# A change to a kernel

A Trainium2 kernel in raw Bass. Each change is traced through the code before it is run; then its result is given, and at the end why.

## The inputs

From the reference program:

~~~python
D_MODEL = 1024
BATCH = 1
SEQ = 512
DEPTH = 2
N_MIXERS = 2
HEAD_DIM = 128
N_MAIN_HEADS = 12
N_MEM_HEADS = 4
N_MEM = 256
INNER = (N_MAIN_HEADS + N_MEM_HEADS) * HEAD_DIM
MAIN_W = N_MAIN_HEADS * HEAD_DIM
MEM_W = N_MEM_HEADS * HEAD_DIM
RET_KEY_DIM = HEAD_DIM // 2
BLOCK_Q = 128
RET_CHUNK = 128
ROPE_BASE = 10000.0
EPS = 1e-6
NEG = -1e30
FOX_IN = 3 * MAIN_W + N_MAIN_HEADS + MEM_W + INNER
RET_IN = 2 * N_MAIN_HEADS * RET_KEY_DIM + MAIN_W + MEM_W + INNER
N_FOX = len(range(0, DEPTH, N_MIXERS))
N_RET = len(range(1, DEPTH, N_MIXERS))
DEPTH_2 = 1
DILATED_PATTERNS = ((128, 1), (512, 4), (2048, 16))
N_GROUPS = len(DILATED_PATTERNS)
HEADS_PER_GROUP = 4
N_HEADS_A = N_GROUPS * HEADS_PER_GROUP
QKV_WIDTH = N_HEADS_A * HEAD_DIM
ATTN_OUT = HEADS_PER_GROUP * HEAD_DIM
CONV_DIM = D_MODEL
CONV_WIDTH = 31
D_FF = 2816
FFN_CONV_WIDTH = 3
N_BUCKETS = 32
MAX_DISTANCE = 2048
IN_WIDTH = 3 * QKV_WIDTH + 2 * CONV_DIM + 2 * D_MODEL
RMS_EPS = 1e-6
LN_EPS = 1e-5
def setup_inputs(seed=0):
    out = dict(first_inputs(seed))
    for name, value in second_inputs(seed + 1).items():
        if name != "x":
            out[name + "_2"] = value
    return out
def setup_inputs(seed=0):
    import zlib
    import numpy as np
    out = dict(_drawn_inputs(seed))
    spreads = {}
    factors = {'mem_norm_g': 8.0, 'b_gate_2': 8.0, 'conv_ln_b_2': 3.381, 'ffn_conv_b_2': 3.38}
    for name, (base, spread) in spreads.items():
        noise = np.random.default_rng([zlib.crc32(name.encode()), seed]).standard_normal(out[name].shape)
        drawn = base * np.exp(spread * noise) if base else spread * noise
        out[name] = __import__('jax').numpy.asarray(drawn.astype(out[name].dtype))
    for name, factor in factors.items():
        out[name] = (out[name] * factor).astype(out[name].dtype)
    return out
~~~

## The kernel

This version passes the check below. Parts that the changes do not touch are left out, as marked.

~~~python
from contextlib import ExitStack
from typing import NamedTuple
import concourse.bass as bass
import numpy as np
from concourse import mybir
F32 = mybir.dt.float32
F32R = mybir.dt.float32r
BF16 = mybir.dt.bfloat16
ALU = mybir.AluOpType
ACT = mybir.ActivationFunctionType
AX = mybir.AxisListType.X
P = 128
S = 512
D = 1024
KC = D // P
NT = S // P
NMEM = 256
MT = NMEM // P
HEADS = 12
# ... lines 20 to 22 left out
INNER = MAIN_W + MEM_W
# ... lines 24 to 29 left out
SCALE = float(P) ** -0.5
GROUPS = 3
# ... lines 32 to 43 left out
TRI = [0, 512, 896, 1152]
# ... lines 45 to 60 left out
    def g(self, i, k):
        return i * self.ng + (self.G + k)
    def bank(self, k, i=0):
        return (i * self.ng + self.G + k) % 2
# ... lines 65 to 86 left out
def build(nc, t, out):
    PH, TOTAL = phases()
    order = list(PH)
    ctx = ExitStack()
    with ctx:
        def sb(name, shape, dt=F32, scope=ctx):
            return scope.enter_context(nc.sbuf_tensor(name, shape, dt))
        def pb(name):
            return ctx.enter_context(nc.psum_tensor(name, [P, 512], F32))
        def sem(name):
            return ctx.enter_context(nc.semaphore(name))
# ... lines 98 to 109 left out
        rms = sb("rms", [P, S])
# ... lines 111 to 117 left out
        x_sums, x_logs, x_roots = small[:, 48:52], small[:, 52:56], small[:, 56:60]
# ... lines 119 to 130 left out
        with ExitStack() as one:
            with ExitStack() as kept:
                values = sb("values", [P, HEADS, S], F32, kept)
            Oh = sb("Oh", [P, INNER // P, S], F32R, one)
            Ol = sb("Ol", [P, INNER // P, S], F32R, one)
            Mh = sb("Mh", [P, KC, NMEM], F32R, one)
            Ml = sb("Ml", [P, KC, NMEM], F32R, one)
            q = sb("q", [P, S], F32, one)
            k = sb("k", [P, S], F32, one)
            vT = sb("vT", [P, S], F32, one)
            with ExitStack() as squared:
# ... lines 142 to 162 stand in the diff
            Ah = sb("Ah", [P, JOINED, S], F32R, two)
            Al = sb("Al", [P, JOINED, S], F32R, two)
            rms1 = sb("rms1", [P, S], F32, two)
            yc = sb("yc", [P, S], F32, two)
            mg, ta, tc = sq, sq2, acc
            with ExitStack() as conv:
                cin = sb("cin", [P, KC, S + CONV - 1], F32, conv)
            with ExitStack() as norm:
# ... lines 171 to 173 left out
            with ExitStack() as dil:
                dq = [sb(f"dq{g}", [P, S], F32, dil) for g in range(GROUPS)]
# ... lines 176 to 200 left out
        proj = [pb(f"proj{i}") for i in range(2)]
        A = [pb(f"A{i}") for i in range(4)]
        PV = pb("PV")
# ... lines 204 to 233 left out
        evac = sem("evac")
        in_x = [sem(f"in_x{part}") for part in range(X_PARTS)]
        in_mem, in_vec, in_const = sem("in_mem"), sem("in_vec"), sem("in_const")
        in_rope, in_bucket, in_c, in_btab = sem("in_rope"), sem("in_bucket"), sem("in_c"), sem("in_btab")
# ... lines 238 to 246 left out
        h_hi, h_ready = sem("h_hi"), sem("h_ready")
        sq_ready, sq2_ready, acc_done = sem("sq_ready"), sem("sq2_ready"), sem("acc_done")
        stats, rms_ready, sq2_scaled, sq2_summed = sem("stats"), sem("rms_ready"), sem("sq2_scaled"), sem("sq2_summed")
# ... lines 250 to 255 stand in the diff
        r_low_made = sem("r_low_made")
        r_swap, r_roped, r_tanh, r_table = (sem(x) for x in ("r_swap", "r_roped", "r_tanh", "r_table"))
        v_summed, v_spread, v_rooted, v_kept = ([sem(x + str(L)) for L in range(2)] for x in ("v_summed", "v_spread", "v_rooted", "v_kept"))
# ... lines 259 to 274 left out
        def since(eng, s, value):
            if not isinstance(value, int) or value > 0:
                eng.wait_ge(s, value)
# ... lines 278 to 304 left out
        def source(name, i, b):
# ... lines 306 to 309 left out
            if name in ("mem0", "mem1"):
                L = int(name[-1])
# ... lines 312 to 338 left out
        def rows_of(name, i, b, ahead):
            n = PH[name].n(i, b) + ahead
            if isinstance(n, int):
                of = next(x for x in reversed(order) if PH[x].B <= n)
# ... lines 343 to 352 left out
        def ret_place(e, j):
            bank, at = ((A[e], 0), (A[2 + e], 0), (PV, 2 * P * e), (A[2 + e], 3 * P))[j]
            return bank[:, at:at + S - j * P]
        ret_sum = (PV, A[0])
        others = (VT, PV, *proj)
        v_banks = ((others, A, others), (A, others, A))
        def by_columns(x):
# ... lines 360 to 365 stand in the diff
            def load(name, i, b, par=0):
                ph = PH[name]
                n, s = ph.n(i, b), ph.slot(par, b)
                w, col, row, rows = source(name, i, b)
                since(sp, w_used, n - (RING - 1))
# ... lines 371 to 389 left out
            sp.dma_start(memin[:], rows_by(t["mem"][0], "(a p) n -> p a n")).then_inc(in_mem, 16)
# ... lines 391 to 439 left out
        def _(pool):
            def split(name, i, b, par=0):
# ... lines 442 to 447 left out
                pool.tensor_tensor(wlo[s][:, 0:r, :], wraw[s][:, 0:r, :], whi[s][:, 0:r, :].bitcast(F32), ALU.subtract).then_inc(w_lo, 1)
            pool.memset(rb[:], 1.0).then_inc(rb_set, 1)
            for n in range(LO_AHEAD):
                pool.wait_ge(w_hi, n + 1)
                pool.tensor_tensor(wlo[n][:], wraw[n][:], whi[n][:].bitcast(F32), ALU.subtract).then_inc(w_lo, 1)
            split("forget", 0, 0)
            def fox_turn(i):
                split("fox", i, 0, i)
                split("fox", i, 1, i)
                if i == 0:
                    split("fox", 0, 2)
                    for b in range(4):
# ... lines 460 to 467 stand in the diff
                    row = c_dram[0:1, :]
                else:
                    pool.wait_ge(maxed, i)
# ... lines 471 to 482 left out
            def ret_turn(i):
                for e in range(2):
                    since(pool, r_decayed, 2 * i + (e - 1))
                    src = t["c_decay"][2 * i + e] if isinstance(i, int) else t["c_decay"][bass.ds(2 * i + e, 1)].rearrange("a p n -> (a p) n")
                    pool.dma_start(decay[e][:], src).then_inc(in_decay[e], 16)
# ... lines 488 to 493 left out
                        for b in range(PH[name].nb):
                            split(name, h * pars + par, b, par)
            fox_turn(0)
# ... lines 497 to 502 stand in the diff
            pool.wait_ge(maxed, HEADS)
            ret_turn(0)
# ... lines 505 to 510 left out
            for g in range(GROUPS):
# ... lines 512 to 552 left out
        def _(act):
            own = Own(act, act_own)
            f = act.activation
            def split(name, i, b, par=0):
# ... lines 557 to 564 left out
                f(whi[s][:, 0:r, :], wraw[s][:, 0:r, :], ACT.Copy).then_inc(w_hi, 1)
# ... lines 566 to 569 left out
            def rms_of(src, dst, k, ready=stats):
# ... lines 571 to 573 left out
                f(dst[:], src[:], ACT.Exp, scale=-0.5).then_inc(rms_ready, 1)
            def first_hi(n):
                act.wait_ge(w_landed[n], 16)
                f(whi[n][:], wraw[n][:], ACT.Copy).then_inc(w_hi, 1)
            def first_h(c):
                act.wait_ge(turned0, 2 + c)
                f(Hh[:, c, :], x_bank[c][:], ACT.Identity, scale=vec[:, V_NORM + c:V_NORM + c + 1]).then_inc(h_hi, 1)
# ... lines 581 to 594 left out
            for c in range(X_DVE, KC):
                act.wait_ge(h_ready, c + 1)
                f(X[:, c, :], x_bank[c][:], ACT.Copy).then_inc(x_done, 1)
# ... lines 598 to 607 left out
            f(x_roots, x_logs, ACT.Exp, scale=-0.5).then_inc(x_rooted, 1)
# ... lines 609 to 623 left out
            def mem_high(c):
                act.wait_ge(mem_turned, c + 1)
                f(Mh[:, c, :], A[c % 4][:, 0:NMEM], ACT.Identity, scale=vec[:, V_MEM + c:V_MEM + c + 1]).then_inc(mem_hi, 1)
            def exps(u, widths, at):
                act.wait_ge(maxed, u + 1)
                for i in range(NT):
                    to = probs[:, at[i]:at[i] + widths[i]]
                    f(to, to if widths is FOXW else A[i][:, 0:widths[i]], ACT.Exp, bias=negmax[:, i:i + 1],
                      accum_out=rowsum[:, i:i + 1]).then_inc(exped, 1)
            def copy_probsT(u, kind):
# ... lines 634 to 640 stand in the diff
                ins.then_inc(probs_out, 1)
            def z_and_v(name, i, u):
                act.wait_ge(evac, PH[name].g(i, 2 if name == "fox" else 3) + 1)
                f(ztanh[:], z[0][:], ACT.Tanh, scale=0.5).then_inc(z_tanh, 1)
                if name == "fox":
                    return
                act.wait_ge(v_turned, u - HEADS + 1)
# ... lines 648 to 653 stand in the diff
                if name == "fox":
# ... lines 655 to 662 stand in the diff
                if before == "fox":
                    exps(u - 1, FOXW, FOXAT)
                elif before == "mem":
                    exps(u - 1, MEMW, MEMAT)
                split(name, i, 1)
                if before == "mem":
                    copy_probsT(u - 1, before)
                split(name, i, 2)
                if before == "fox":
                    copy_probsT(u - 1, before)
                split(name, i, 3)
                z_and_v(name, i, u)
            def ret_square(r, e):
# ... lines 676 to 679 left out
                f(r_high[e][:], osq[e][:], ACT.Copy).then_inc(r_ob, 1)
# ... lines 681 to 687 left out
            def ret_tanh(i, e):
                act.wait_ge(evac, PH["ret"].g(i, 2 + e) + 1)
                since(act, r_table, i * 2 + e)
                f(ztanh[:], z[e][:], ACT.Tanh, scale=0.5).then_inc(r_tanh, 1)
            def ret_swap(i, b):
                ph = PH["ret"]
                act.wait_ge(w_used, ph.n(i, b) + 1)
                src = proj[ph.bank(b)]
                for a in range(4):
                    ins = f(swapped[32 * a:32 * a + 32, :], src[32 * (a ^ 1):32 * (a ^ 1) + 32, :], ACT.Copy)
                ins.then_inc(r_swap, 1)
            def keep_values(L, group):
                for j in range(NT):
                    if j < NT - 1:
# ... lines 702 to 708 stand in the diff
                    if b in (4, 8):
                        keep_values(L, b // 4 - 1)
                    split("val" + str(L), 0, b)
# ... lines 712 to 717 stand in the diff
                ret_square(i * 2 + 1, 1)
                ret_tanh(i, 1)
                ret_rms(i * 2, 0)
                ret_rms(i * 2 + 1, 1)
            def ret_turn(i):
# ... lines 723 to 725 left out
                since(act, r_roped, i * 2)
# ... lines 727 to 733 left out
            def wo_step(name, i, kk):
                ph = PH[name]
                L = int(name[-1])
# ... lines 737 to 746 left out
                f(hc, xc, ACT.Identity, scale=col(V_NORM + 8 if L == 0 else V_FINALPRE)).then_inc(h_hi, 1)
# ... lines 748 to 780 left out
            act.wait_ge(v_kept[1], 8)
# ... lines 782 to 812 left out
            def d_store(h, lay):
                act.wait_ge(d_exped, 2 * h + lay + 1)
                to = (stats_by_tile, stats_by_residue)[lay](h, lay)
                act.dma_start(to, dstat[:, 16 * lay:16 * lay + 8], allow_slow_non_contiguous=True).then_inc(d_stored, 16)
            def d_load(h, lay):
                act.wait_ge(d_stored, 16 * (2 * h + (2 if lay == 0 else 1)))
                of = (stats_by_tile, stats_by_residue)[lay](h, 1 - lay)
                act.dma_start(dstat[:, 16 * lay + 8:16 * lay + 16], of, allow_slow_non_contiguous=True).then_inc(d_came, 16)
# ... lines 821 to 829 left out
            def d_copy(h, x, bank):
                act.wait_ge(d_turned, 4 * h + x + 1)
                at, w = PART[x]
                f(dST[:, at:at + w], A[bank][:, 0:w], ACT.Copy).then_inc(d_out, 1)
            def d_result(h):
                act.wait_ge(d_pv, h + 1)
                f(Ah[:, h, :], PV[:], ACT.Copy).then_inc(d_hi, 1)
            def d_vtok(h, g):
                act.wait_ge(d_vturned, GROUPS * h + g + 1)
                f(dv[g][:].rearrange("p a b -> p (a b)"), VT[:], ACT.Copy).then_inc(d_v, 1)
            def layer_norm(b):
# ... lines 841 to 857 left out
                if 6 <= b < 10:
                    for c in (2 * b - 12, 2 * b - 11):
                        act.wait_ge(l_gated, c + 1)
                        f(Ch[:, c, :], C[:, c, :], ACT.Copy, scale=0.5).then_inc(l_hi, 1)
# ... lines 862 to 897 left out
            def mix_hi(i):
                act.wait_ge(m_mixed, i + 1)
                apart(act, act_turn)
                f(Gh[:, i, :] if isinstance(i, int) else Gh[:, bass.ds(i, 1), :].rearrange("p a n -> p (a n)"),
                  mixed[:], ACT.Copy, scale=0.5).then_inc(m_hi, 1)
# ... lines 903 to 936 left out
            f(sq2[:], proj[PH["out"].bank(1)][:], ACT.Square).then_inc(sq_last, 1)
            act.sem_inc(sq_ready, 1)
            rms_of(VT, VT, 4)
            def up_high(c):
                act.wait_ge(x_done, KC + c + 1)
                f(Hh[:, c, :], A[c % 4][:], ACT.Identity, scale=vec[:, V_FPRE + c:V_FPRE + c + 1]).then_inc(h_hi, 1)
            def up_keep(c):
# ... lines 944 to 947 left out
                f(X[:, c, :], A[c % 4][:], ACT.Copy).then_inc(x_kept, 1)
# ... lines 949 to 961 left out
            def up_last(i):
                act.wait_ge(u_f, i + 1)
                apart(act, act_turn)
                f(Fh[:, i, :] if isinstance(i, int) else Fh[:, bass.ds(i, 1), :].rearrange("p a n -> p (a n)"),
                  ff[:], ACT.Copy).then_inc(u_hi, 1)
            def keep_rows(k):
                act.wait_ge(o_turned, k + 1)
                f(xtok[:, k % NT, k // NT * S:(k // NT + 1) * S], VT[:], ACT.Copy).then_inc(o_act, 1)
            def up_turn(i, before, par):
                ph = PH["up"]
                for b, (src, dst) in enumerate(((ug, A[par]), (uv, A[2 + par]))):
# ... lines 973 to 978 left out
                    f(dst[:], src[:, FFC - 1:FFC - 1 + S], ACT.Identity, scale=taps_of(i, 2, b), bias=taps_of(i, 3, b)).then_inc(u_conv0, 1)
# ... lines 980 to 1008 left out
        def _(dve):
            own = Own(dve, dve_own)
            tt, ts, stt = dve.tensor_tensor, dve.tensor_scalar, dve.scalar_tensor_tensor
# ... lines 1012 to 1018 left out
            dve.tensor_copy(vec[:, 0:16], PV[:, 0:16]).then_inc(taken0, 1)
# ... lines 1020 to 1022 left out
            def first_low(c):
                dve.wait_ge(h_hi, c + 1)
                stt(Hl[:, c, :], x_bank[c][:], vec[:, V_NORM + c:V_NORM + c + 1], Hh[:, c, :].bitcast(F32),
                    ALU.mult, ALU.subtract).then_inc(h_ready, 1)
# ... lines 1027 to 1034 left out
            dve.tensor_copy(f_x, proj[PH["forget"].bank(0)][0:HEADS, :]).then_inc(evac, 1)
            dve.wait_ge(x_rooted, 1)
            tt(sq[:].rearrange("p (a b) -> p a b", a=NT), ident[:].unsqueeze(1).broadcast_to([P, NT, P]),
               x_roots.unsqueeze(2).broadcast_to([P, NT, P]), ALU.mult).then_inc(x_diag, 1)
            dve.wait_ge(x_spread, 1)
            ts(rms[:], A[3][:], float(D), None, ALU.mult).then_inc(rms_ready, 1)
# ... lines 1041 to 1043 left out
            stt(q[:], proj[fox.bank(0)][:], SCALE, rms[:], ALU.mult, ALU.mult).then_inc(evac, 1)
# ... lines 1045 to 1059 left out
            tt(k[:], proj[fox.bank(1)][:], rms[:], ALU.mult).then_inc(evac, 1)
# ... lines 1061 to 1069 left out
            ts(dwT[:, 0:KC * CONV], PV[:, 0:KC * CONV], 0.5, None, ALU.mult)
            dve.tensor_copy(ffT[:], PV[:, 256:256 + 8 * FC]).then_inc(taken0, 1)
            dve.wait_ge(f_act, 2)
            tt(f_a, f_a, f_x, ALU.subtract).then_inc(f_step, 1)
            dve.wait_ge(f_step, 3)
            dve.tensor_tensor_scan(f_b, f_one, f_a, 0.0, ALU.mult, ALU.add).then_inc(c_ready, 1)
            def mem_low(c):
                dve.wait_ge(mem_hi, c + 1)
                stt(Ml[:, c, :], A[c % 4][:, 0:NMEM], vec[:, V_MEM + c:V_MEM + c + 1], Mh[:, c, :].bitcast(F32),
                    ALU.mult, ALU.subtract).then_inc(mem_lo, 1)
            arrived("fox", 0, 2)
            tt(z[0][:], proj[fox.bank(2)][:], rms[:], ALU.mult).then_inc(evac, 1)
# ... lines 1082 to 1087 stand in the diff
                for i in range(NT):
                    dve.wait_ge(scores, u * 4 + (i + 1))
                    if widths is FOXW:
# ... lines 1091 to 1114 left out
            def gate_of(u):
                dve.wait_ge(z_tanh, u + 1)
                stt(gate[0][:], ztanh[:], 1.0, z[0][:], ALU.add, ALU.mult).then_inc(gated, 1)
            def head_out(u, head, last=False):
                dve.wait_ge(pv_done, u + 1)
                dve.wait_ge(gated, u + 1)
                stt(ob[0][:], PV[:], 0.5, gate[0][:], ALU.mult, ALU.mult).then_inc(o_done, 1)
# ... lines 1122 to 1129 left out
            def softmax_turn(name, i, u, before, head):
                ph = PH[name]
                late = name == "mem0" and before == "fox"
                if before in ("fox", "mem"):
                    softmax(u - 1, *((FOXW, FOXAT) if before == "fox" else (MEMW, MEMAT)))
                    gate_of(u - 1)
                if before == "ret":
                    ret_low(HEADS - 2, 0)
                    ret_low(HEADS - 1, 1)
                    ret_gate(HEADS // 2 - 1, 1)
                    dve.wait_ge(r_table, HEADS)
# ... lines 1141 to 1149 stand in the diff
                    return
                stt(qm, proj[ph.bank(0)][:], SCALE, rms[:], ALU.mult, ALU.mult).then_inc(evac, 1)
                if before == "ret":
                    ret_out(HEADS - 1, 1)
                arrived(name, i, 1)
                dve.tensor_copy(km, proj[ph.bank(1)][:, 0:NMEM]).then_inc(evac, 1)
                arrived(name, i, 2)
# ... lines 1157 to 1162 stand in the diff
                    head_out(u - 1, head)
            def ret_decay(r, e, pair):
                dve.wait_ge(r_scores, pair + 1)
                dve.wait_ge(in_decay[e], pair * 16 + 16)
                since(dve, r_pv, r - 1)
                for j in range(NT):
                    ins = tt(decayed[e][:, TRI[j]:TRI[j] + S - j * P], ret_place(e, j), decay[e][:, 0:S - j * P], ALU.mult)
                ins.then_inc(r_decayed, 1)
            def ret_out(r, e):
                dve.wait_ge(r_rms, r + 1)
                dve.wait_ge(r_table, r + 1)
                own.mark(stt(gate[e][:], gate[e][:], 0.5, A[2 + e][:], ALU.mult, ALU.mult))
# ... lines 1175 to 1179 left out
                tt(ch(Ol, r), ret_sum[e][:], ch(Oh, r).bitcast(F32), ALU.subtract).then_inc(r_out, 1)
            def ret_low(r, e):
                dve.wait_ge(r_ob, r + 1)
                tt(r_low[e][:], osq[e][:], r_high[e][:].bitcast(F32), ALU.subtract).then_inc(r_low_made, 1)
            def ret_gate(i, e):
                dve.wait_ge(r_tanh, i * 2 + (e + 1))
                stt(gate[e][:], ztanh[:], 1.0, z[e][:], ALU.add, ALU.mult).then_inc(r_table, 1)
            def rope(i, b, dst):
# ... lines 1188 to 1190 left out
                tt(dst[:], proj[ph.bank(b)][:], rcos[:], ALU.mult).then_inc(evac, 1)
# ... lines 1192 to 1195 left out
            def ret_turn(i):
# ... lines 1197 to 1207 left out
                tt(z[0][:], proj[ph.bank(2)][:], rms[:], ALU.mult).then_inc(evac, 1)
# ... lines 1209 to 1213 left out
                tt(z[1][:], proj[ph.bank(3)][:], rms[:], ALU.mult).then_inc(evac, 1)
            def wo_step(name, i, kk):
                ph = PH[name]
                L = int(name[-1])
# ... lines 1218 to 1223 left out
                tt(ch(X, c), ch(X, c), proj[ph.bank(kk)][:], ALU.add).then_inc(evac, 1)
                dve.wait_ge(h_hi, c + (KC * (L + 1) + 1))
                stt(ch(Hl, c), ch(X, c), col(V_NORM + 8 if L == 0 else V_FINALPRE), ch(Hh, c).bitcast(F32),
                    ALU.mult, ALU.subtract).then_inc(h_ready, 1)
                dve.wait_ge(sq_ready, c + (KC * L + 1))
# ... lines 1229 to 1237 left out
                else:
                    dve.wait_ge(acc_done, c + KC * L)
# ... lines 1240 to 1258 left out
            dve.wait_ge(in_rope, 32)
# ... lines 1260 to 1282 left out
            tt(rms[:], rms[:], A[0][:], ALU.mult).then_inc(sq2_scaled, 1)
# ... lines 1284 to 1308 left out
            for c in range(KC):
# ... lines 1310 to 1312 left out
                tt(cval, banks[0][:], rms[:], ALU.mult).then_inc(evac, 1)
# ... lines 1314 to 1316 left out
                tt(cgate, banks[1][:], rms[:], ALU.mult).then_inc(evac, 1)
# ... lines 1318 to 1321 left out
                stt(cin[:, c, CONV - 1:], ctanh, 1.0, cval, ALU.add, ALU.mult).then_inc(g_in, 1)
                dve.wait_ge(g_in, c + 1)
            def d_soft(h, lay):
                dve.wait_ge(in_btab, 16 * GROUPS)
# ... lines 1326 to 1355 left out
            def d_result(h):
                dve.wait_ge(d_hi, h + 1)
                tt(Al[:, h, :], PV[:], Ah[:, h, :].bitcast(F32), ALU.subtract).then_inc(d_lo, 1)
            def layer_norm(b):
                if b == 2:
                    dve.wait_ge(l_mean, 1)
                    for c in range(KC):
                        tt(C[:, c, :], C[:, c, :], A[3][:], ALU.subtract).then_inc(l_centred, 1)
# ... lines 1364 to 1367 left out
                if 6 <= b < 10:
                    for c in (2 * b - 12, 2 * b - 11):
                        dve.wait_ge(l_tanh, c + 1)
                        stt(C[:, c, :], squares[:, c, :], 1.0, C[:, c, :], ALU.add, ALU.mult).then_inc(l_gated, 1)
                if 7 <= b:
                    for c in (2 * b - 14, 2 * b - 13):
                        dve.wait_ge(l_hi, c + 1)
                        stt(Cl[:, c, :], C[:, c, :], 0.5, Ch[:, c, :].bitcast(F32), ALU.mult, ALU.subtract).then_inc(l_lo, 1)
            ph = PH["dil"]
            last = JOINED - 1
            for h in range(JOINED):
                for b in range(9):
# ... lines 1380 to 1382 left out
                    src, scale = proj[ph.bank(nb)][:], rms[:]
                    if g:
                        src, scale = residues(src), residues(scale)
# ... lines 1386 to 1419 left out
            def mix_conv(i):
                arrived("mix", i, 2)
                dve.wait_ge(m_tanh, i * 2 + 2)
                stt(yc[:], tc[:], 1.0, proj[PH["mix"].bank(2)][:], ALU.add, ALU.mult).then_inc(evac, 1)
            def mix_sum(i):
                arrived("mix", i, 3)
                stt(ya[:], ta[:], 1.0, proj[PH["mix"].bank(3)][:], ALU.add, ALU.mult).then_inc(evac, 1)
                dve.wait_ge(evac, PH["mix"].g(i, 3) + 1)
                tt(mixed[:], ya[:], yc[:], ALU.add).then_inc(m_mixed, 1)
            def mix_lo(i):
                dve.wait_ge(m_hi, i + 1)
                stt(ch(Gl, i), mixed[:], 0.5, ch(Gh, i).bitcast(F32), ALU.mult, ALU.subtract).then_inc(m_lo, 1)
# ... lines 1432 to 1458 left out
            for c in range(KC):
# ... lines 1460 to 1463 left out
                dve.tensor_copy(Y[:, c, :], proj[PH["out"].bank(b)][:]).then_inc(evac, 1)
# ... lines 1465 to 1467 left out
            def up_scale(c):
                since(dve, x_kept, c - 3)
                stt(A[c % 4][:], Y[:, c, :], vec[:, V_MPOST + c:V_MPOST + c + 1], VT[:], ALU.mult, ALU.mult).then_inc(y_scaled, 1)
# ... lines 1471 to 1473 left out
            def up_low(c):
                dve.wait_ge(h_hi, 3 * KC + c + 1)
                stt(Hl[:, c, :], A[c % 4][:], vec[:, V_FPRE + c:V_FPRE + c + 1], Hh[:, c, :].bitcast(F32),
                    ALU.mult, ALU.subtract).then_inc(h_ready, 1)
# ... lines 1478 to 1492 left out
            def up_f(i, par):
                dve.wait_ge(u_tanh, i + 1)
                stt(ff[:], gelu[:], 1.0, A[2 + par][:], ALU.mult, ALU.mult).then_inc(u_f, 1)
            def up_lo(i):
                dve.wait_ge(u_hi, i + 1)
                tt(ch(Fl, i), ff[:], ch(Fh, i).bitcast(F32), ALU.subtract).then_inc(u_lo, 1)
            def up_turn(i, before, par):
# ... lines 1500 to 1502 left out
                for b, src in enumerate((ug, uv)):
                    arrived("up", i, b)
                    bank = (PV, A[3])[b] if first else proj[ph.bank(b)]
                    tt(src[:, FFC - 1:FFC - 1 + S], bank[:], rms[:], ALU.mult).then_inc(evac, 1)
# ... lines 1507 to 1535 left out
            for i in range(NT):
# ... lines 1537 to 1542 left out
                for h in range(2):
                    y, at = y_bank[i][h][:], slice(h * S, (h + 1) * S)
                    stt(xtok[:, i, at], y, y_roots[:, i:i + 1], xtok[:, i, at], ALU.mult, ALU.add).then_inc(o_dve, 1)
        @block.tensor
        def _(pe):
            mm = pe.matmul
            def products(name, i, b, kk, acts, n=S, first=True, last=True, chunks=KC, each=None, par=0, bank=None, free=None):
                ph = PH[name]
                s = ph.slot(par, b)
                if first:
                    since(pe, evac, ph.g(i, kk) - 1 if free is None else free)
                pe.wait_ge(w_lo, ph.n(i, b) + 1)
                dst = (bank or proj[ph.bank(kk, i if name == "fox" else 0)])[:, 0:n]
                ah, al, base = acts
                for c in range(chunks):
                    if each:
                        each(c)
                    xh, xl = ah[:, base + c, 0:n], al[:, base + c, 0:n]
                    mm(dst, whi[s][:, c, :], xh, start=(first and c == 0), stop=False)
                    mm(dst, whi[s][:, c, :], xl, start=False, stop=False)
                    ins = mm(dst, wlo[s][:, c, :], xh, start=False, stop=(last and c == chunks - 1))
                ins.then_inc(w_used, 1)
            H = (Hh, Hl, 0)
            M = (Mh, Ml, 0)
            pe.wait_ge(in_const, 32)
            pe.transpose(PV[:, 0:16], vrows[0:16, :], ident[0:16, 0:16]).then_inc(turned0, 1)
# ... lines 1569 to 1621 left out
            for c in range(KC):
                pe.transpose(PV[:, c * CONV:(c + 1) * CONV], dwrows[:, c * P:(c + 1) * P], ident[0:CONV, 0:CONV])
            for c in range(4):
                ins = pe.transpose(PV[:, 256 + c * 2 * FC:256 + (c + 1) * 2 * FC], ffrows[:, c, :], ident[0:2 * FC, 0:2 * FC])
            ins.then_inc(turned0, 1)
            def turn_mem(c):
                for a in range(MT):
                    ins = pe.transpose(A[c % 4][:, a * P:(a + 1) * P], memin[:, a, c * P:(c + 1) * P], ident[:])
# ... lines 1630 to 1640 stand in the diff
                for j in range(NT):
                    mm(A[j][:, 0:NMEM], qm[:, j * P:(j + 1) * P], km, start=True, stop=True).then_inc(scores, 1)
            FOXAT = [0, 128, 384, 768]
            def turn_probs(u, kind):
                pe.wait_ge(normed, u + 1)
                if kind == "fox":
                    for j in range(NT):
                        for i in range(j, NT):
                            ins = pe.transpose(A[j][:, (i - j) * P:(i - j + 1) * P],
                                               probs[:, FOXAT[i] + j * P:FOXAT[i] + (j + 1) * P], ident[:])
                else:
                    for j in range(MT):
                        for i in range(NT):
                            ins = pe.transpose(A[j][:, i * P:(i + 1) * P],
# ... lines 1655 to 1668 stand in the diff
                ins.then_inc(pv_done, 1)
            def turn_values(name, i, u):
                pe.wait_ge(evac, PH[name].g(i, 2) + 1)
                since(pe, v_out, u - HEADS)
# ... lines 1673 to 1675 left out
            def softmax_turn(name, i, u, before):
                acts, n = (H, S) if name == "fox" else (M, NMEM)
                late = name == "mem0" and before == "fox"
# ... lines 1679 to 1688 stand in the diff
                    fox_scores(u - 1)
                elif before == "mem":
                    mem_scores(name, i - 1, u - 1)
                if before:
                    products(name, i, 0, 0, H, each=ret_means(HEADS // 2 - 1) if before == "ret" else None)
                    products(name, i, 1, 1, acts, n)
                if before in ("fox", "mem") and not late:
                    turn_probs(u - 1, before)
                products(name, i, 2, 2, acts, n)
                if late:
                    turn_probs(u - 1, before)
                elif before in ("fox", "mem"):
# ... lines 1701 to 1723 left out
            def ret_mean(r, e):
                pe.wait_ge(r_low_made, r + 1)
                mm(A[2 + e][:], mean_r[:], r_high[e][:], start=True, stop=False)
                mm(A[2 + e][:], mean_r[:], r_low[e][:], start=False, stop=True).then_inc(r_ms, 1)
            def ret_means(i):
                return lambda c: (ret_mean(i * 2, 0), ret_mean(i * 2 + 1, 1)) if c == 4 else None
            def ret_turn(i):
# ... lines 1731 to 1733 left out
                pe.wait_ge(v_kept[1], HEADS)
# ... lines 1735 to 1755 left out
            def values_of(L, b, ready=0):
# ... lines 1757 to 1759 left out
                high, low = by_columns(whi[s]), by_columns(wlo[s])
# ... lines 1761 to 1763 left out
                for c, j in parts:
# ... lines 1765 to 1767 left out
                    if L == 0 and (x, j) == (0, NT - 1):
                        pe.wait_ge(evac, PH["fox"].g(0, 2) + 1)
                    mm(y, Hh[:, x, at], high[:, c, :], start=(x == 0), stop=False)
                    mm(y, Hl[:, x, at], high[:, c, :], start=False, stop=False)
                    ins = mm(y, Hh[:, x, at], low[:, c, :], start=False, stop=(x == KC - 1))
                    if x == KC - 1 and j < NT - 1:
                        ins.then_inc(v_summed[L], 1)
                ins.then_inc(w_used, 1)
            pe.wait_ge(taken0, 3)
            pe.wait_ge(b_out, 2)
            pe.wait_ge(evac, PH["fox"].g(0, 1) + 1)
            for b in range(HEADS):
# ... lines 1780 to 1786 stand in the diff
                    pe.wait_ge(rms_ready, 1)
                    for x in range(4):
                        turn_mem(x)
                if b == 1:
# ... lines 1791 to 1797 stand in the diff
            softmax_turn("mem0", 0, HEADS, "fox")
            with pe.Fori(1, MEM_HEADS) as i:
                softmax_turn("mem0", i, i + HEADS, "mem")
# ... lines 1801 to 1804 left out
            pe.wait_ge(probs_out, HEADS + MEM_HEADS)
            pe.wait_ge(o_done, HEADS + MEM_HEADS)
            for b in range(HEADS):
# ... lines 1808 to 1810 left out
                if b == 8:
                    pe.wait_ge(v_kept[1], 4)
# ... lines 1813 to 1820 left out
            pe.wait_ge(v_kept[1], 8)
# ... lines 1822 to 1832 left out
            pe.wait_ge(probs_out, HEADS + 2 * MEM_HEADS)
            pe.wait_ge(o_done, HEADS + 2 * MEM_HEADS)
            products("glu", 0, 0, 0, H, each=lambda c: pe.wait_ge(h_ready, 2 * KC + c + 1))
# ... lines 1836 to 1868 left out
            def d_weigh_band(h):
                pe.wait_ge(d_out, 4 * h + 2)
                pe.wait_ge(d_v, GROUPS * h + 1)
# ... lines 1872 to 1877 left out
            def d_weigh_residues(h, half):
                pe.wait_ge(d_out, 4 * h + 3 + half)
                pe.wait_ge(d_v, GROUPS * (h + 1))
# ... lines 1881 to 2009 left out
            def down_part(f, i, h):
                s = dn.slot(f // 2 % 2, f % 2)
                y, at, w = y_bank[i][h][:], slice(i * P, (i + 1) * P), slice(4 * h, 4 * h + 4)
                high, low = (x[s][:, w, :].rearrange("p c n -> p (c n)") for x in (whi, wlo))
# ... lines 2014 to 2056 left out
def tables():
# ... lines 2058 to 2063 left out
    out["c_cos"] = np.tile(np.cos(ang), (4, 1)).astype(f)
# ... lines 2065 to 2098 left out
~~~

## The check

Each version is built for the chip and then run in the instruction-level simulator with its race detector on. The run must end, and the outputs must be finite and agree with the reference within bounds. A version can fail by a data race, a semaphore race, a deadlock, NaN or inf, wrong values, a read of memory that it has not written, or a refusal by the build. The simulator fills memory that was never written with NaN and refuses most reads of bytes that still belong to an earlier tile.

## Change 1, to the kernel above

~~~diff
--- before.py
+++ after.py
@@ -142,21 +142,30 @@
                 r_high = [sb(f"r_high{e}", [P, S], F32R, squared) for e in range(2)]
             vtok = [sb(f"vtok{e}", [P, NT, P], F32, one) for e in range(2)]
             probs = sb("probs", [P, 1280], F32, one)
+            with ExitStack() as halves:
+                probs_high = sb("probs_high", [P, 1280], F32R, halves)
             probsT = sb("probsT", [P, 1280], F32, one)
-            z = [sb(f"z{e}", [P, S], F32, one) for e in range(2)]
-            gate = [sb(f"gate{e}", [P, S], F32, one) for e in range(2)]
+            z0, gate0 = sb("z0", [P, S], F32, one), sb("gate0", [P, S], F32, one)
+            with ExitStack() as halves:
+                k_low = sb("k_low", [P, S], F32R, halves)
+            z1 = sb("z1", [P, S], F32, one)
+            with ExitStack() as halves:
+                probs_low = sb("probs_low", [P, 1280], F32R, halves)
+            gate1 = sb("gate1", [P, S], F32, one)
+            rcos = sb("rcos", [P, S], F32, one)
+            rsin = sb("rsin", [P, S], F32, one)
+            z, gate = (z0, z1), (gate0, gate1)
             with ExitStack() as squared:
                 r_low = [sb(f"r_low{e}", [P, S], F32R, squared) for e in range(2)]
             ob = [sb(f"ob{e}", [P, S], F32, one) for e in range(2)]
             ztanh = sb("ztanh", [P, S], F32, one)
             decay = [sb(f"decay{e}", [P, S], F32, one) for e in range(2)]
-            rcos = sb("rcos", [P, S], F32, one)
-            rsin = sb("rsin", [P, S], F32, one)
             mean_r = sb("mean_r", [P, P], F32R, one)
         f_x, f_a, f_b, f_one = probs[0:HEADS, 0:S], probs[0:HEADS, S:2 * S], probsT[0:HEADS, 0:S], probsT[0:HEADS, S:2 * S]
         cbias, cdiag = decay[0], decay[1]
         osq, decayed = (sq2, sq), (probsT, probs)
         maskf, acc2 = sq2[:, 0:P], z[0]
+        q_high, k_high, q_low = r_high[0], r_high[1], r_low[1]
         qm, km = z[1][:, :], vT[:, NMEM:2 * NMEM]
         with ExitStack() as two:
             C = sb("C", [P, KC, S], F32, two)
@@ -250,6 +259,8 @@
         f_step, f_act, c_ready = sem("f_step"), sem("f_act"), sem("c_ready")
         scores, maxed, exped, normed = sem("scores"), sem("maxed"), sem("exped"), sem("normed")
         turned, probs_out, pv_done, o_done = sem("turned"), sem("probs_out"), sem("pv_done"), sem("o_done")
+        qk_high_made, qk_low_made, p_high, p_low, v_low = (sem(x) for x in ("qk_high_made", "qk_low_made", "p_high", "p_low", "v_low"))
+        qk_scaled, qk_first = sem("qk_scaled"), sem("qk_first")
         v_turned, v_out, z_tanh, gated = sem("v_turned"), sem("v_out"), sem("z_tanh"), sem("gated")
         r_scores, r_decayed, r_pv, r_ob, r_ms, r_rms, r_out = (sem(x) for x in ("r_scores", "r_decayed", "r_pv", "r_ob", "r_ms", "r_rms", "r_out"))
         r_half = sem("r_half")
@@ -360,6 +371,9 @@
             return x[:].rearrange("p c n -> p (c n)").rearrange("p (c n) -> p c n", c=2)
         def kept_values(group, j):
             return values[:, 4 * group:4 * group + 4, j * P:(j + 1) * P]
+        def split_values(group, j):
+            at = slice(4 * group, 4 * group + 4), slice(j * P, (j + 1) * P)
+            return Oh[:, at[0], at[1]], Ol[:, at[0], at[1]]
         block = ctx.enter_context(nc.Block())
         @block.sync
         def _(sp):
@@ -460,8 +474,6 @@
                         split("val0", 0, b)
                     pool.wait_ge(b_out, 2)
                     pool.dma_start(b_dram, bias_rows[:]).then_inc(b_stored, 16)
-                    pool.dma_start(rcos[:], t["c_cos"]).then_inc(in_rope, 16)
-                    pool.dma_start(rsin[:], t["c_sin"]).then_inc(in_rope, 16)
                     pool.wait_ge(c_ready, 1)
                     pool.dma_start(c_dram, f_b).then_inc(c_stored, 16)
                     pool.wait_ge(c_stored, 16)
@@ -497,6 +509,9 @@
             for i in range(1, HEADS):
                 fox_turn(i)
             turns("mem0")
+            pool.wait_ge(pv_done, HEADS)
+            pool.dma_start(rcos[:], t["c_cos"]).then_inc(in_rope, 16)
+            pool.dma_start(rsin[:], t["c_sin"]).then_inc(in_rope, 16)
             turns("wo0")
             for b in range(HEADS):
                 split("val1", 0, b)
@@ -634,7 +649,9 @@
                 act.wait_ge(turned, u + 1)
                 if kind == "fox":
                     for j in range(NT):
-                        ins = f(probsT[:, TRI[j]:TRI[j] + S - j * P], A[j][:, 0:S - j * P], ACT.Copy)
+                        ins = f(probs_high[:, TRI[j]:TRI[j] + S - j * P], A[j][:, 0:S - j * P], ACT.Copy)
+                        if j < NT - 1:
+                            ins.then_inc(p_high, 1)
                 else:
                     for j in range(MT):
                         ins = f(probsT[:, j * S:(j + 1) * S], A[j][:], ACT.Copy)
@@ -648,6 +665,15 @@
                 f(vtok[0][:].rearrange("p a b -> p (a b)")[:, 0:NMEM], VT[:, 0:NMEM], ACT.Copy).then_inc(v_out, 1)
             FOXW, FOXAT = [P * (i + 1) for i in range(NT)], [0, 128, 384, 768]
             MEMW, MEMAT = [NMEM] * NT, [NMEM * i for i in range(NT)]
+            def high_of(i, b):
+                if i == 0:
+                    act.wait_ge(evac, PH["fox"].g(0, b) + 1)
+                    f((q_high, k_high)[b][:], (q, k)[b][:], ACT.Copy).then_inc(qk_high_made, 1)
+                    return
+                src = proj[PH["fox"].bank(b, i)]
+                act.wait_ge(qk_scaled, 2 * (i - 1) + b + 1)
+                f((q_high, k_high)[b][:], src[:], ACT.Copy).then_inc(qk_high_made, 1)
+                f((q, k)[b][:, 0:P], src[:, 0:P], ACT.Copy).then_inc(qk_first, 1)
             def softmax_turn(name, i, u, before):
                 if before == "ret":
                     ret_finish(HEADS // 2 - 1)
@@ -655,8 +681,10 @@
                     split(name, i, 0, i)
                     exps(u - 1, FOXW, FOXAT)
                     split(name, i, 1, i)
+                    high_of(i, 0)
                     copy_probsT(u - 1, before)
                     split(name, i, 2, i)
+                    high_of(i, 1)
                     z_and_v(name, i, u)
                     return
                 split(name, i, 0)
@@ -702,7 +730,8 @@
                         act.wait_ge(v_summed[L], (NT - 1) * group + j + 1)
                     else:
                         act.wait_ge(w_used, PH["val" + str(L)].n(0, 4 * group + 3) + 1)
-                    f(kept_values(group, j), v_banks[L][group][j][:].rearrange("p (h n) -> p h n", h=4), ACT.Identity,
+                    to = kept_values(group, j) if L else split_values(group, j)[0]
+                    f(to, v_banks[L][group][j][:].rearrange("p (h n) -> p h n", h=4), ACT.Identity,
                       scale=(x_roots, v_roots)[L][:, j:j + 1]).then_inc(v_kept[L], 1)
             def value_turns(L):
                 for b in range(HEADS):
@@ -712,6 +741,9 @@
                     if L == 0 and b < 2:
                         for c in range(4 * b, 4 * b + 4):
                             mem_high(c)
+                    if L == 0 and b == 2:
+                        high_of(0, 0)
+                        high_of(0, 1)
                 keep_values(L, 2)
             def ret_finish(i):
                 ret_square(i * 2, 0)
@@ -1082,6 +1114,30 @@
             dve.wait_ge(taken0, 2)
             for c in range(KC):
                 mem_low(c)
+            def low_of(i, b):
+                dve.wait_ge(qk_high_made, 2 * i + b + 1)
+                src = proj[PH["fox"].bank(b, i)] if i else (q, k)[b]
+                ins = tt((q_low, k_low)[b][:], src[:], (q_high, k_high)[b][:].bitcast(F32), ALU.subtract)
+                ins.then_inc(evac if i else qk_low_made, 1)
+            def low_values(group):
+                for j in range(NT):
+                    high, low = split_values(group, j)
+                    dve.wait_ge(v_kept[0], NT * group + j + 1)
+                    stt(low, v_banks[0][group][j][:].rearrange("p (h n) -> p h n", h=4), x_roots[:, j:j + 1],
+                        high.bitcast(F32), ALU.mult, ALU.subtract).then_inc(v_low, 1)
+            def low_probs(u):
+                for j in range(NT):
+                    if j < NT - 1:
+                        dve.wait_ge(p_high, (NT - 1) * u + j + 1)
+                    else:
+                        dve.wait_ge(probs_out, u + 1)
+                    at = slice(TRI[j], TRI[j] + S - j * P)
+                    ins = tt(probs_low[:, at], A[j][:, 0:S - j * P], probs_high[:, at].bitcast(F32), ALU.subtract)
+                ins.then_inc(p_low, 1)
+            low_of(0, 0)
+            low_of(0, 1)
+            for group in range(GROUPS):
+                low_values(group)
             def softmax(u, widths, at):
                 if widths is FOXW:
                     dve.wait_ge(c_masked, u + 1)
@@ -1141,9 +1197,14 @@
                     ret_out(HEADS - 2, 0)
                 arrived(name, i, 0)
                 if name == "fox":
-                    stt(q[:], proj[ph.bank(0, i)][:], SCALE, rms[:], ALU.mult, ALU.mult).then_inc(evac, 1)
+                    x = proj[ph.bank(0, i)][:]
+                    stt(x, x, SCALE, rms[:], ALU.mult, ALU.mult).then_inc(qk_scaled, 1)
+                    low_of(i, 0)
+                    low_probs(u - 1)
                     arrived(name, i, 1)
-                    tt(k[:], proj[ph.bank(1, i)][:], rms[:], ALU.mult).then_inc(evac, 1)
+                    x = proj[ph.bank(1, i)][:]
+                    tt(x, x, rms[:], ALU.mult).then_inc(qk_scaled, 1)
+                    low_of(i, 1)
                     head_out(u - 1, head)
                     arrived(name, i, 2)
                     tt(z[0][:], proj[ph.bank(2, i)][:], rms[:], ALU.mult).then_inc(evac, 1)
@@ -1157,6 +1218,8 @@
                 dve.tensor_copy(vT[:, 0:NMEM], proj[ph.bank(2)][:, 0:NMEM]).then_inc(evac, 1)
                 if before in ("fox", "mem") and not late:
                     head_out(u - 1, head)
+                if late:
+                    low_probs(u - 1)
                 arrived(name, i, 3)
                 tt(z[0][:], proj[ph.bank(3)][:], rms[:], ALU.mult).then_inc(evac, 1)
                 if late:
@@ -1630,11 +1693,18 @@
                 ins.then_inc(mem_turned, 1)
             products("fox", 0, 2, 2, H)
             def fox_scores(u):
-                pe.wait_ge(evac, PH["fox"].g(u, 1) + 1)
-                since(pe, probs_out, u)
-                for i in range(NT):
-                    w = P * (i + 1)
-                    mm(A[i][:, 0:w], q[:, i * P:(i + 1) * P], k[:, 0:w], start=True, stop=True).then_inc(scores, 1)
+                if u:
+                    pe.wait_ge(evac, PH["fox"].g(u, 1) + 1)
+                    pe.wait_ge(qk_first, 2 * u)
+                else:
+                    pe.wait_ge(qk_low_made, 2)
+                since(pe, p_low, u)
+                mm(A[0][:, 0:P], q[:, 0:P], k[:, 0:P], start=True, stop=True).then_inc(scores, 1)
+                for i in range(1, NT):
+                    to, at, w = A[i][:, 0:P * (i + 1)], slice(i * P, (i + 1) * P), P * (i + 1)
+                    mm(to, q_high[:, at], k_high[:, 0:w], start=True, stop=False)
+                    mm(to, q_high[:, at], k_low[:, 0:w], start=False, stop=False)
+                    mm(to, q_low[:, at], k_high[:, 0:w], start=False, stop=True).then_inc(scores, 1)
             def mem_scores(name, i, u):
                 pe.wait_ge(evac, PH[name].g(i, 1) + 1)
                 pe.wait_ge(probs_out, u)
@@ -1655,14 +1725,18 @@
                                                probs[:, NMEM * i + j * P:NMEM * i + (j + 1) * P], ident[:])
                 ins.then_inc(turned, 1)
             def weigh_values(u, kind):
-                pe.wait_ge(probs_out, u + 1)
-                if kind == "mem":
+                if kind == "fox":
+                    pe.wait_ge(p_low, u + 1)
+                else:
+                    pe.wait_ge(probs_out, u + 1)
                     pe.wait_ge(v_out, u - HEADS + 1)
                 since(pe, o_done, u)
                 if kind == "fox":
                     for j in range(NT):
-                        ins = mm(PV[:, j * P:S], values[:, u, j * P:(j + 1) * P], probsT[:, TRI[j]:TRI[j] + S - j * P],
-                                 start=(j == 0), stop=(j == NT - 1))
+                        to, of, at = PV[:, j * P:S], slice(j * P, (j + 1) * P), slice(TRI[j], TRI[j] + S - j * P)
+                        mm(to, Oh[:, u, of], probs_high[:, at], start=(j == 0), stop=False)
+                        mm(to, Oh[:, u, of], probs_low[:, at], start=False, stop=False)
+                        ins = mm(to, Ol[:, u, of], probs_high[:, at], start=False, stop=(j == NT - 1))
                 else:
                     for j in range(MT):
                         ins = mm(PV[:], vtok[0][:, j, :], probsT[:, j * S:(j + 1) * S], start=(j == 0), stop=(j == MT - 1))
@@ -1679,10 +1753,9 @@
                 if name == "fox":
                     fox_scores(u - 1)
                     if i == 1:
-                        pe.wait_ge(v_kept[0], HEADS)
+                        pe.wait_ge(v_low, HEADS)
                     products(name, i, 0, 0, H, par=i)
-                    products(name, i, 1, 1, H, par=i)
-                    turn_probs(u - 1, before)
+                    products(name, i, 1, 1, H, par=i, each=lambda c: turn_probs(u - 1, before) if c == 4 else None)
                     products(name, i, 2, 2, H, par=i, each=lambda c: weigh_values(u - 1, before) if c == 4 else None)
                     return
                 if before == "fox":
@@ -1780,7 +1853,7 @@
                 if b == 4:
                     pe.wait_ge(mem_lo, KC)
                 if b == 8:
-                    pe.wait_ge(v_kept[0], 4)
+                    pe.wait_ge(v_low, 4)
                 values_of(0, b)
                 if b == 0:
                     pe.wait_ge(mem_scaled, MT)
@@ -1791,7 +1864,7 @@
                     for x in range(4, KC):
                         pe.wait_ge(mem_lo, x - 3)
                         turn_mem(x)
-            pe.wait_ge(v_kept[0], 8)
+            pe.wait_ge(v_low, 8)
             for i in range(1, HEADS):
                 softmax_turn("fox", i, i, "fox")
             pe.wait_ge(mem_lo, KC)
~~~

### Trace

1. The hunks, in order.
 - Allocation: `probs_high` shares bytes with `probsT`, `k_low` with `z1`, and `probs_low` with what follows `z1`. `rcos`/`rsin` move up. `q_high`, `k_high`, `q_low` name `r_high[0]`, `r_high[1]`, `r_low[1]`.
 - Seven semaphores are new. `split_values` gives views of `Oh`/`Ol`.
 - Pool: the rope DMAs move behind `pv_done >= HEADS`.
 - ACT: `copy_probsT` writes `probs_high` with `p_high`; `high_of` is new; `keep_values(0, …)` writes `Oh`.
 - DVE: `low_of`, `low_values`, `low_probs` are new; q and k are scaled in place in `proj`.
 - PE: split scores and split weighted values; `turn_probs` moves inside product 1; `v_kept[0]` waits become `v_low`.

2. Do the aliases collide? `probs_low` is 1280 floats over `gate1` (512), `rcos` (512) and the first 256 of `rsin`. The printed fox and mem code uses `gate[0]` only. The rope tables load after `pv_done` reaches 12, which is the completion of `weigh_values(11)`, the last reader of `probs_low`. `k_low` lies under `z1`, which is `qm`. The first `qm` write follows `arrived("mem0", 0, 0)`, and PE issues that product after `fox_scores(11)`; TensorE matmuls complete in program order. These overlays close.

3. Can the moved Pool wait hang? `turns("mem0")` precedes it, and `weigh_values(11)` needs only mem0 products of turn 0, whose splits are then issued. DVE's `in_rope >= 32` comes later, in the retention code. No cycle appears.

4. `probs_high` over `probsT`: the mem copy for u=12 waits `turned >= 13`, and PE issues that transpose after `weigh_values(11)`. Its early tenant `f_b` is read by the DMA to `c_dram`, and Pool waits `c_stored` before the bias path that leads to the first exps. This closes as far as the lines are printed.

5. Does storing values in `Oh`/`Ol` collide with head outputs? `values` was allocated in `kept`, just before `Oh` and closed, so it already lay at `Oh`'s start. Head u's values are chunk u. `head_out` waits `pv_done >= u+1`, so the reads are over before an output can replace them. The address helper lines are left out. Other early tenants of `Ol` are not printed.

6. Legality and counts. `low_values` has one PSUM input and one SBUF input, with a `[P,1]` scalar. `low_probs` also has one of each. `p_high` gets 3 per turn, and `low_probs(u)` waits `3*u+j+1` for j=0..2, then `probs_out >= u+1`. `v_kept[0]` totals 12, matched by `NT*group+j+1`. ACT has left bank `A[j]` when DVE reads it, because DVE waits on that tile's own increment. The weighted sum starts with `PV[:, 0:512]`, so later, narrower outputs add onto started columns.

7. First q/k: `high_of(0,b)` waits `evac` and copies from SBUF `q`,`k`; `low_of(0,b)` waits `qk_high_made` 1 and 2; `fox_scores(0)` waits `qk_low_made >= 2`. This route does not touch `proj`.

8. Turn i=1, b=0. DVE scales `proj[bank(0,1)]` and raises `qk_scaled` to 1. ACT waits for 1, then issues
 `f((q_high, k_high)[b][:], src[:], ACT.Copy).then_inc(qk_high_made, 1)`
 and next
 `f((q, k)[b][:, 0:P], src[:, 0:P], ACT.Copy).then_inc(qk_first, 1)`.
 The first completion makes `qk_high_made` 3. DVE's `low_of(1,0)` waits exactly for 3 and reads all 512 columns of the same `src`.

9. Does anything keep ACT's second copy away from that DVE read? DVE waits only on the first copy. ACT waits on nothing between its two copies. Both therefore read one PSUM bank, on all quadrants, in the same window. The Trainium skill's PSUM page counts ScalarE-read against VectorE-read on one bank and quadrant as a collision, even when both only read. The opening code orders such a pair: `act.wait_ge(h_ready, c + 1)` stands before ACT reads `x_bank[c]` again after DVE's `first_low`. Here no such wait exists.

10. Does the bank's release also miss that copy? `low_of(1,0)` increments `evac`. Product 2 of the turn uses the bank of product 0, since `bank` is taken mod 2, and waits `evac` for `ph.g(i, kk) - 1`, which is `g(i,0)+1`: exactly this increment. `qk_first` is awaited only by the later `fox_scores(i)`, `pe.wait_ge(qk_first, 2 * u)`. PE's first `start=True` write to the bank therefore has no direct wait on ACT's 128-column read.

11. Is there an indirect order through other semaphores? Product 2 also waits `w_lo` for its weights, which follows ACT's `w_hi`. Pool splits `LO_AHEAD` blocks in advance, and `rows_of` carries an `ahead` argument, so the weights of block 2 appear to be split before `high_of(i,0)`; the exact lines are left out. Within product 1, `turn_probs` waits `normed`, from exps that ACT issued before `high_of`. `p_low` does come after ACT's later copies, but it is awaited at c=4 of product 2, after the writes at c=0. No printed line orders the copy before PE's write.

12. Does b=1 have the same second hole? Its bank is next written by product 0 of turn i+1, and `fox_scores(i)` is issued before that with `qk_first >= 2*i`. The PE side closes for b=1. The ACT/DVE read pair of step 9 remains, in all 11 turns. In a middle turn, i=6, the waits are `qk_scaled` 11 and 12 and `qk_high_made` 13 and 14, with the same gap; at i=11 they are 21, 22 and 23, 24.

13. Could the q copy overwrite `q[:,0:P]` while old scores still read it? ACT writes it after `qk_scaled`, hence after product 0 of turn i, which PE issues after `fox_scores(i-1)`. That closes.

14. Weighing. The aliases, counts and values hold where printed. The `qk_first` copy shares a PSUM bank with DVE's low subtraction on every fox turn from 1 on, and for b=0 PE can take the bank without waiting for it. The forecast is a race or bank conflict at the first fox turn after head 0, ahead of any numerical comparison. The remaining doubt lies in the omitted split lines and in whether the detector reports read against read.

Verdict before the run: it fails with a data race (chance of passing: 14 in 100).

### Result

The version failed with a data race.

~~~text
PsumBankConflict: PSUM bank conflict (core 0): DVE READ(proj0) and the earlier Activation READ(proj0) both use PSUM bank 0, partitions 0-31, and nothing orders them: the earlier instruction is Activation instruction #74 and engine DVE is only synchronized with Activation instructions through #73.
Prior Instruction I-1686 : ACT Activation out=[dt.float32@q_set:[[512, 128], [1, 128]]] in=[dt.float32@proj0_set:[[512, 128], [1, 128]], 0, 1, 0] func=ActivationFunctionType.Copy  update:S[qk_first]++1
Current Instruction I-3876 : DVE TensorTensor wait:S[qk_high_made]>=3 out=[dt.float32r@r_low1_set:[[512, 128], [1, 512]]] in=[dt.float32@proj0_set:[[512, 128], [1, 512]], dt.float32@r_high0_set:[[512, 128], [1, 512]]] op=AluOpType.subtract  update:S[evac]++1
~~~

## Trying a fix

Step 9 already found this. The message's earlier reader, Activation #74, raises `qk_first`; DVE's subtraction waits `qk_high_made >= 3`, only through #73. Both use `proj0`. Step 10's release lacks the same order. Making `low_of` wait for its `qk_first` count supplies both, since its `evac` increment follows.

~~~diff
--- before.py
+++ after.py
@@ -1117,4 +1117,6 @@
             def low_of(i, b):
                 dve.wait_ge(qk_high_made, 2 * i + b + 1)
+                if i:
+                    dve.wait_ge(qk_first, 2 * (i - 1) + b + 1)
                 src = proj[PH["fox"].bank(b, i)] if i else (q, k)[b]
                 ins = tt((q_low, k_low)[b][:], src[:], (q_high, k_high)[b][:].bitcast(F32), ALU.subtract)
~~~

For turn i, `qk_first` reaches `2 * (i - 1) + b + 1` exactly at the copy of that bank: 1 and 2 at turn 1, 21 and 22 at turn 11. ACT's copy waits for nothing DVE issues later, so no cycle appears. The `evac` increment then releases the bank to PE after both readers. No space is added. The remaining risk is a fault hidden until now, most likely an early tenant of `Ol` or of the new overlays in left-out lines. Chance of passing: 73 in 100.

The patched version passed the check.

The pass confirms that waiting for `qk_first` closes the reported pair, and no further fault appeared; the patched version was not run on a chip. The patch cures the fault. It gives up only the overlap of ACT's 128-column copy with DVE's subtraction, which was itself the conflict. The older waits on `qk_high_made` for i > 0 and on `qk_first` in `fox_scores` are now redundant, though no run tested dropping them.

## Why change 1 failed

The rule is on the Trainium skill's PSUM page: two engines may not use one bank and quadrant at the same time, reads included. Before the change, the printed fox turns had only DVE reading the q and k banks, so there was no second reader to order.

A chip could return wrong data here. The page records ScalarE-read with VectorE-read raising `PSUM_COLLISION` on 20 of 20 executes, mostly with wrong data. This kernel on a chip: not run.

The trace in hindsight. The forecast was right. Steps 8 and 9 decided it, and both hold.

Step 10's further door, PE taking the q bank after `evac` while ACT still reads, was not reported on its own, as the run stopped at the read pair. Whether that door was open rests on the left-out split lines that step 11 names. In the patched version it is shut either way, since the `evac` increment of `low_of` now follows the wait on `qk_first`.

Steps 4, 5 and 11 leaned on left-out lines; step 11's "appear to be split" about `LO_AHEAD` is a guess. Since the patched version keeps the overlays, the moved Pool wait and the counts, its result settles steps 2 to 7 for the checker.

To carry over. When an engine uses a PSUM bank more than once before another engine uses the same bank and quadrant, check that the other engine is ordered after the last of those uses, directly or through other waits, even if both engines only read.
